# A change to a kernel

A Trainium2 kernel in Tile. Each change is traced through the code before it is run; then its result is given, and at the end why.

## The inputs

From the reference program:

~~~python
D_MODEL = 1024
BATCH = 1
SEQ = 2048
DEPTH = 1
CHUNK = 64
N_MIXERS = 3
N_HEADS = 16
HEAD_DIM = D_MODEL // N_HEADS
Q_BLOCK = 128
SG_CHUNK = 128
SG_WIDTH = D_MODEL
SG_GROUPS = 8
SG_GROUP_DIM = SG_WIDTH // SG_GROUPS
CONV_WIDTH = 31
D_FF = 4 * D_MODEL
N_A = (DEPTH + 2) // N_MIXERS
N_B = (DEPTH + 1) // N_MIXERS
N_C = DEPTH // N_MIXERS
EPS = 1e-6
kernel_name = "chunk_causal_hybrid_fox_gmlp_conformer"
_drawn_inputs = setup_inputs
def setup_inputs(seed: int = 0) -> dict:
    key = jax.random.key(seed)
    ks = iter(jax.random.split(key, 40))
    D = D_MODEL
    def nrm(shape, scale):
        return jax.random.normal(next(ks), shape, jnp.float32) * scale
    def gain(shape):
        return 1.0 + nrm(shape, 0.05)
    return {
        "x": nrm((BATCH, SEQ, D), 1.0),
        "c": nrm((BATCH, D), 1.0),
        "norm_mix": gain((DEPTH, D)),
        "norm_mlp": gain((DEPTH, D)),
        "w_ada": nrm((DEPTH, D, 6 * D), 0.5 * D ** -0.5),
        "b_ada": nrm((DEPTH, 6 * D), 0.02),
        "w_mlp_in": nrm((DEPTH, D, D_FF), D ** -0.5),
        "w_mlp_out": nrm((DEPTH, D_FF, D), D_FF ** -0.5),
        "fox_w_in": nrm((N_A, D, 3 * D + N_HEADS), D ** -0.5),
        "fox_b_f": jax.random.uniform(next(ks), (N_A, N_HEADS), jnp.float32, 1.0, 6.0),
        "fox_q_norm": gain((N_A, HEAD_DIM)),
        "fox_k_norm": gain((N_A, HEAD_DIM)),
        "fox_w_out": nrm((N_A, D, D), D ** -0.5),
        "sg_w_in": nrm((N_B, D, 2 * SG_WIDTH), D ** -0.5),
        "sg_ln_g": gain((N_B, SG_WIDTH)),
        "sg_ln_b": nrm((N_B, SG_WIDTH), 0.02),
        "sg_w_s": nrm((N_B, SG_GROUPS, SG_CHUNK, SG_CHUNK), 0.5 * SG_CHUNK ** -0.5),
        "sg_b_s": 1.0 + nrm((N_B, SG_GROUPS, SG_CHUNK), 0.02),
        "sg_w_out": nrm((N_B, SG_WIDTH, D), SG_WIDTH ** -0.5),
        "cv_w_pw1": nrm((N_C, D, 2 * D), D ** -0.5),
        "cv_b_pw1": nrm((N_C, 2 * D), 0.02),
        "cv_w_dw": nrm((N_C, CONV_WIDTH, D), CONV_WIDTH ** -0.5),
        "cv_b_dw": nrm((N_C, D), 0.02),
        "cv_ln_g": gain((N_C, D)),
        "cv_ln_b": nrm((N_C, D), 0.02),
        "cv_w_pw2": nrm((N_C, D, D), D ** -0.5),
        "cv_b_pw2": nrm((N_C, D), 0.02),
    }
def setup_inputs(seed=0):
    import zlib
    import numpy as np
    out = dict(_drawn_inputs(seed))
    spreads = {}
    factors = {'norm_mix': 7.907, 'fox_q_norm': 8.0, 'fox_k_norm': 8.0, 'norm_mlp': 6.373}
    for name, (base, spread) in spreads.items():
        noise = np.random.default_rng([zlib.crc32(name.encode()), seed]).standard_normal(out[name].shape)
        drawn = base * np.exp(spread * noise) if base else spread * noise
        out[name] = __import__('jax').numpy.asarray(drawn.astype(out[name].dtype))
    for name, factor in factors.items():
        out[name] = (out[name] * factor).astype(out[name].dtype)
    return out
~~~

## The kernel

This version passes the check below. Parts that the changes do not touch are left out, as marked.

~~~python
from contextlib import ExitStack
import concourse.bass as bass
import concourse.tile as tile
from concourse import mybir
from concourse._compat import with_exitstack
F32 = mybir.dt.float32
F32R = mybir.dt.float32r
F16 = mybir.dt.float16
BF16 = mybir.dt.bfloat16
AF = mybir.ActivationFunctionType
ALU = mybir.AluOpType
AX = mybir.AxisListType
PSUM = bass.MemoryType.PSUM
DRAM = bass.MemoryType.DRAM
P = 128
S = 2048
D = 1024
FF = 4096
NH = 16
HD = 64
KB = D // P
NT = S // P
TJ = 512
NJ = S // TJ
RB = TJ // P
NG = NH // 2
NFB = FF // P
EPS = 1e-6
MASK = -1.0e30
PSCALE = 32768.0
PW = 1024
NL, NPH, NPT, NK, NQD = 4, 4, 5, 5, 1
@with_exitstack
def fox_layer(ctx, tc, x, c, norm_mix, norm_mlp, w_ada, b_ada, w_mlp_in, w_mlp_out,
# ... lines 35 to 40 left out
    con = ctx.enter_context(tc.tile_pool(name="con", bufs=1))
    dram = ctx.enter_context(tc.tile_pool(name="dram", bufs=1, space=DRAM))
    hT_d = [dram.tile([P, KB, P], F32, name=f"hT_d{t}") for t in range(NT)]
    nF_d = [dram.tile([NH, TJ], F32, name=f"nF_d{j}") for j in range(NJ)]
    o_d = [[dram.tile([P, P], F32, name=f"o_d{t}_{g}") for g in range(NG)] for t in range(NT)]
    gate_d = dram.tile([2, D], F32, name="gate_d")
    x1_d = [dram.tile([P, D], F32, name=f"x1_d{t}") for t in range(NT)]
    h2_d = [[dram.tile([P, 2, TJ], F32, name=f"h2_d{j}_{k}") for k in range(KB)] for j in range(NJ)]
    ident = con.tile([P, P], F32, name="ident")
# ... lines 50 to 52 left out
    identb = con.tile([P, P], BF16, name="identb")
    nc.vector.tensor_copy(identb, ident)
    maskf = con.tile([P, P], F32, name="maskf")
# ... lines 56 to 58 left out
    maskb = con.tile([P, P], BF16, name="maskb")
    nc.vector.tensor_copy(maskb, maskf)
    ones = con.tile([P, 2], F32, name="ones")
    nc.vector.memset(ones, 1.0)
    bf_bc = con.tile([P, NH], F32, name="bf_bc")
    nc.sync.dma_start(bf_bc, fox_b_f.broadcast_to([P, NH]))
    NR = 8 + 8 + 8 + 48 + 2
    rows = con.tile([P, P], F32, name="rows")
# ... lines 67 to 73 left out
    cols = con.tile([P, NR], F32, name="cols")
    qgain = con.tile([P, 1], F32, name="qgain")
    ones128 = con.tile([P, P], F32, name="ones128")
    nc.vector.memset(ones128, 1.0)
    hs2 = con.tile([P, 2], F32, name="hs2")
    vsc = con.tile([P, NG], F32, name="vsc")
    osc = con.tile([P, NG], F32, name="osc")
    cact = con.tile([P, KB], F32, name="cact")
    modm = con.tile([P, 2, KB], F32, name="modm")
    modf = con.tile([P, 2, KB], F32, name="modf")
    def rstd_of(pool, ss, inv_n, n, nm):
        v = pool.tile([P, n], F32, tag=f"rs_v{n}", name=f"v_{nm}", bufs=2)
        y = pool.tile([P, n], F32, tag=f"rs_y{n}", name=f"y_{nm}", bufs=2)
        t = pool.tile([P, n], F32, tag=f"rs_t{n}", name=f"t_{nm}", bufs=2)
        nc.vector.tensor_scalar(v, ss, inv_n, EPS, op0=ALU.mult, op1=ALU.add)
        nc.scalar.activation(t, v, AF.Ln)
        nc.scalar.activation(y, t, AF.Exp, scale=-0.5)
        nc.vector.tensor_tensor(t, y, y, op=ALU.mult)
        nc.vector.tensor_tensor(t, t, v, op=ALU.mult)
        nc.vector.tensor_scalar(t, t, -0.5, 1.5, op0=ALU.mult, op1=ALU.add)
        nc.vector.tensor_tensor(y, y, t, op=ALU.mult)
        return y
    with ExitStack() as st:
        sb = st.enter_context(tc.tile_pool(name="sb", bufs=2))
        psS = st.enter_context(tc.tile_pool(name="psS", bufs=3, space=PSUM))
        psO = st.enter_context(tc.tile_pool(name="psO", bufs=2, space=PSUM))
        psT = st.enter_context(tc.tile_pool(name="psT", bufs=3, space=PSUM))
        psQ = psT
        def big(nm):
            return sb.tile([P, S], F32, tag="L", name=nm, bufs=NL)
        pt = psT.tile([P, TJ], F32, tag="T", name="ptrows")
        nc.tensor.transpose(pt[:, :NR], rows[:NR, :], ident[:NR, :NR])
        nc.vector.tensor_copy(cols, pt[:, :NR])
        nc.vector.scalar_tensor_tensor(qgain, cols[:, 72:73], 1.0 / 8.0, cols[:, 73:74],
# ... lines 108 to 112 left out
        def ada_acc(sec):
            acc = sb.tile([P, S], F32, tag="L", name=f"acc{sec}", bufs=NL)
            for kb in range(KB):
                wt = big(f"wa{sec}_{kb}")
                nc.sync.dma_start(wt, w_ada[kb * P:(kb + 1) * P, sec * D:(sec + 2) * D])
                if kb == 0:
                    nc.vector.tensor_scalar(acc, wt, cact[:, 0:1], None, op0=ALU.mult)
                else:
                    nc.vector.scalar_tensor_tensor(acc, wt, cact[:, kb:kb + 1], acc,
                                                   op0=ALU.mult, op1=ALU.add)
            return acc
        def ada_cols(acc, off, sec, nm):
            pv = psT.tile([P, TJ], F32, tag="T", name=f"pv{nm}")
            for kb in range(KB):
                nc.tensor.matmul(pv[:, 2 * kb:2 * kb + 2],
                                 lhsT=acc[:, off + kb * P: off + (kb + 1) * P],
                                 rhs=ones, start=True, stop=True)
            v = sb.tile([P, KB], F32, tag="adav", name=f"adav{nm}", bufs=2)
            nc.vector.tensor_tensor(v, pv[:, 0:2 * KB].rearrange("p (k t) -> p k t", t=2)[:, :, 0],
                                    cols[:, 24 + sec * 8:32 + sec * 8], op=ALU.add)
            return v
        def ada_shift_gain(acc, off_sh, off_sc, sec_sh, sec_sc, mod, norm0, nm):
            v = ada_cols(acc, off_sh, sec_sh, nm + "s")
            nc.vector.tensor_copy(mod[:, 0, :], v)
            v = ada_cols(acc, off_sc, sec_sc, nm + "g")
            nc.vector.scalar_tensor_tensor(mod[:, 1, :], v, 1.0, cols[:, norm0:norm0 + 8],
                                           op0=ALU.add, op1=ALU.mult)
        def ada_gate(acc, off, sec, row):
            g = sb.tile([1, D], F32, tag="qk", name=f"gate{row}", bufs=2)
            b = sb.tile([1, D], F32, tag="qk", name=f"gateb{row}", bufs=2)
            nc.sync.dma_start(b, b_ada[:, sec * D:(sec + 1) * D])
            for hf in range(2):
                pg = psT.tile([P, TJ], F32, tag="T", name=f"pg{row}_{hf}")
                nc.tensor.matmul(pg[:1, :], lhsT=ones[:, 0:1],
                                 rhs=acc[:, off + hf * TJ: off + (hf + 1) * TJ],
                                 start=True, stop=True)
                nc.vector.tensor_tensor(g[:, hf * TJ:(hf + 1) * TJ], pg[:1, :],
                                        b[:, hf * TJ:(hf + 1) * TJ], op=ALU.add)
            nc.sync.dma_start(gate_d[row:row + 1, :], g)
        def log_sum(v, dst, nm):
            r = sb.tile([P, 2], F32, tag="lsr", name=f"lsr{nm}", bufs=2)
            nc.vector.tensor_reduce(out=r[:, 0:1], in_=v, axis=AX.X, op=ALU.add)
            nc.vector.tensor_copy(r[:, 1:2], r[:, 0:1])
            pl = psT.tile([P, TJ], F32, tag="T", name=f"pls{nm}")
            nc.tensor.matmul(pl[:, 0:2], lhsT=ones128, rhs=r, start=True, stop=True)
            nc.vector.tensor_scalar(dst, pl[:, 0:2], 2.0, 1.0e-30, op0=ALU.mult, op1=ALU.max)
            nc.scalar.activation(dst, dst, AF.Ln)
        def ada_first():
            acc = ada_acc(0)
            ada_shift_gain(acc, 0, D, 0, 1, modm, 8, "m")
            m2 = sb.tile([P, 2, KB], F32, tag="m2", name="m2", bufs=1)
            nc.vector.tensor_tensor(m2, modm, modm, op=ALU.mult)
            nc.vector.scalar_tensor_tensor(m2[:, 0, :], m2[:, 1, :], float(D), m2[:, 0, :],
                                           op0=ALU.mult, op1=ALU.add)
            log_sum(m2[:, 0, :], hs2, "h")
        def ada_rest():
            acc = ada_acc(2)
            ada_gate(acc, 0, 2, 0)
            v = ada_cols(acc, D, 3, "fs")
            nc.vector.tensor_copy(modf[:, 0, :], v)
            yield
            acc = ada_acc(4)
            v = ada_cols(acc, 0, 4, "fg")
            nc.vector.scalar_tensor_tensor(modf[:, 1, :], v, 1.0, cols[:, 16:24],
                                           op0=ALU.add, op1=ALU.mult)
            ada_gate(acc, D, 5, 1)
            yield
        xn_of = {}
        def norm_load(j):
            ss = sb.tile([P, RB], F32, tag="ss", name=f"ss{j}", bufs=2)
            xs = []
            for t in range(RB):
                xt = sb.tile([P, D], F32, tag=("ph", "pT")[t % 2], name=f"x{j}_{t}", bufs=(NPH, NPT)[t % 2])
                nc.sync.dma_start(xt, x[(j * RB + t) * P:(j * RB + t + 1) * P, :])
                jk = sb.tile([P, D], F32, tag="qk", name=f"jk{j}_{t}", bufs=2)
                nc.scalar.activation(jk, xt, AF.Square, accum_out=ss[:, t:t + 1])
                xs.append(xt)
            rs = rstd_of(sb, ss, 1.0 / D, RB, f"x{j}")
            for t in range(RB):
                nc.vector.tensor_scalar(xs[t], xs[t], rs[:, t:t + 1], None, op0=ALU.mult)
            xn_of[j] = xs
        def norm_transpose(j):
            xs = xn_of.pop(j)
            for kb in range(KB):
                pt = psS.tile([P, TJ], F32, tag="S", name=f"xt{j}_{kb}")
                for t in range(RB):
                    nc.tensor.transpose(pt[:, t * P:(t + 1) * P], xs[t][:, kb * P:(kb + 1) * P], ident)
                ht = sb.tile([P, TJ], F32, tag="F", name=f"ht{j}_{kb}", bufs=10)
                nc.scalar.activation(ht, pt, AF.Identity, scale=modm[:, 1, kb:kb + 1],
                                     bias=modm[:, 0, kb:kb + 1])
                for t in range(RB):
                    nc.sync.dma_start(hT_d[j * RB + t][:, kb, :], ht[:, t * P:(t + 1) * P])
        WN = 3 * P + NH
        wsp = {}
        def load_w(g):
            ts_ = []
            fs = sb.tile([P, KB], F32, tag="fs_", name=f"fs{g}", bufs=2)
            for kb in range(KB):
                wr = sb.tile([P, WN], F32, tag="wr", name=f"wr{g}_{kb}", bufs=2)
                src = w_in[kb * P:(kb + 1) * P, 0:3 * D].rearrange("p (s c) -> p s c", s=3)
                nc.sync.dma_start(wr[:, 0:3 * P].rearrange("p (s c) -> p s c", s=3),
                                  src[:, :, g * P:(g + 1) * P])
                n = 3 * P
                if g == 0:
                    nc.sync.dma_start(wr[:, n:WN], w_in[kb * P:(kb + 1) * P, 3 * D:3 * D + NH])
                    n = WN
                w = sb.tile([P, 2, WN], F32R, tag="w", name=f"w{g}_{kb}", bufs=9)
                nc.scalar.copy(w[:, 0, :n], wr[:, :n])
                nc.gpsimd.tensor_tensor(w[:, 1, :n], wr[:, :n], w[:, 0, :n].bitcast(F32), op=ALU.subtract)
                vj = sb.tile([P, P], F32, tag="vj", name=f"vj{g}_{kb}", bufs=1)
                nc.scalar.activation(vj, wr[:, 2 * P:3 * P], AF.Square, accum_out=fs[:, kb:kb + 1])
                ts_.append(w)
            wsp[g] = ts_
            lw = sb.tile([P, 2], F32, tag="lw", name=f"lw{g}", bufs=2)
            log_sum(fs, lw, f"w{g}")
            nc.vector.tensor_tensor(lw, lw, hs2, op=ALU.add)
            nc.scalar.activation(vsc[:, g:g + 1], lw[:, 0:1], AF.Exp, scale=-0.5)
            nc.vector.tensor_scalar(vsc[:, g:g + 1], vsc[:, g:g + 1], PSCALE, None, op0=ALU.mult)
            nc.vector.reciprocal(osc[:, g:g + 1], vsc[:, g:g + 1])
            nc.vector.tensor_scalar(osc[:, g:g + 1], osc[:, g:g + 1], 1.0 / PSCALE, None, op0=ALU.mult)
        kT, qT, vT, Fb = {}, {}, {}, {}
        carry = [None]
        def forget(j, zt):
            n = RB * NH
            z = zt.rearrange("p a b -> p (a b)")
            def tmp(tag):
                return sb.tile([P, n], F32, tag=tag, name=f"{tag}{j}", bufs=1)
            a, e, s, p = tmp("fa"), tmp("fe"), tmp("fs"), tmp("fp")
            nc.scalar.activation(a, z, AF.Abs)
            nc.scalar.activation(e, a, AF.Exp, scale=-1.0)
            nc.vector.tensor_scalar(a, e, 2.0, None, op0=ALU.add)
            nc.vector.reciprocal(a, a)
            nc.vector.tensor_tensor(s, e, a, op=ALU.mult)
            nc.vector.tensor_tensor(a, s, s, op=ALU.mult)
            nc.vector.tensor_scalar(p, a, 2.0 / 17.0, 2.0 / 15.0, op0=ALU.mult, op1=ALU.add)
            for k in (13, 11, 9, 7, 5, 3, 1):
                nc.vector.tensor_tensor(p, p, a, op=ALU.mult)
                nc.vector.tensor_scalar(p, p, 2.0 / k, None, op0=ALU.add)
            nc.vector.tensor_tensor(p, p, s, op=ALU.mult)
            nc.vector.tensor_scalar(a, z, -1.0, 0.0, op0=ALU.mult, op1=ALU.max)
            nc.vector.tensor_tensor(p, p, a, op=ALU.add)
            pt = psT.tile([P, TJ], F32, tag="T", name=f"pf{j}")
            for t in range(RB):
                nc.tensor.transpose(pt[:NH, t * P:(t + 1) * P], p[:, t * NH:(t + 1) * NH], ident)
            lf = sb.tile([NH, TJ], F32, tag="F", name=f"lf{j}", bufs=10)
            nc.vector.tensor_copy(lf, pt[:NH, :])
            nf = sb.tile([NH, TJ], F32, tag="F", name=f"nf{j}", bufs=10)
            for t in range(RB):
                sl = slice(t * P, (t + 1) * P)
                nc.vector.tensor_tensor_scan(nf[:, sl], lf[:, sl], lf[:, sl], 0.0, ALU.add, ALU.bypass)
                if carry[0] is not None:
                    nc.vector.tensor_scalar(nf[:, sl], nf[:, sl], carry[0], None, op0=ALU.add)
                carry[0] = nf[:, (t + 1) * P - 1:(t + 1) * P]
            nc.sync.dma_start(nF_d[j], nf)
        def load_F(g, j):
            for h in range(2):
                f = sb.tile([P, TJ], F32, tag="F", name=f"F{g}_{h}_{j}", bufs=10)
                nc.sync.dma_start(f, nF_d[j][2 * g + h:2 * g + h + 1, :].broadcast_to([P, TJ]))
                Fb[g, h, j] = f
        split_of = {}
        def split_h(g, i):
            hl = sb.tile([P, KB, P], F32R, tag="hl", name=f"hl{g}_{i}", bufs=3)
            nc.sync.dma_start(hl.bitcast(F32), hT_d[i])
            hh = sb.tile([P, KB, P], F32R, tag="hh", name=f"hh{g}_{i}", bufs=2)
            nc.scalar.copy(hh, hl.bitcast(F32))
            nc.gpsimd.tensor_tensor(hl, hl.bitcast(F32), hh.bitcast(F32), op=ALU.subtract)
            split_of[g, i] = (hh, hl)
        def sweep(g, j):
            n = WN if g == 0 else 3 * P
            qk = sb.tile([P, RB, 2 * P], F32, tag="qk", name=f"qk{g}_{j}", bufs=2)
            vt = sb.tile([P, RB, 2, 2 * HD], F16, tag="v", name=f"v{g}_{j}", bufs=NK)
            if g == 0:
                zt = sb.tile([P, RB, NH], F32, tag="z", name=f"z{j}", bufs=1)
            for t in range(RB):
                if (g, j * RB + t) not in split_of:
                    split_h(g, j * RB + t)
                if t < RB - 1:
                    split_h(g, j * RB + t + 1)
                elif g > 0 and j < NJ - 1:
                    split_h(g, j * RB + t + 1)
                hh, hl = split_of.pop((g, j * RB + t))
                ps = psQ.tile([P, TJ], F32, tag="T", name=f"psq{g}_{j}_{t}")
                for kb in range(KB):
                    w = wsp[g][kb]
                    nc.tensor.matmul(ps[:, :n], lhsT=hh[:, kb, :], rhs=w[:, 0, :n], start=(kb == 0), stop=False)
                    nc.tensor.matmul(ps[:, :n], lhsT=hh[:, kb, :], rhs=w[:, 1, :n], start=False, stop=False)
                    nc.tensor.matmul(ps[:, :n], lhsT=hl[:, kb, :], rhs=w[:, 0, :n], start=False, stop=(kb == KB - 1))
                pv = ps[:, 2 * P:3 * P].rearrange("p (h d) -> p h d", h=2)
                nc.scalar.copy(qk[:, t, :], ps[:, 0:2 * P])
                nc.scalar.activation(vt[:, t, :, 0:HD], pv, AF.Copy, scale=vsc[:, g:g + 1])
                nc.vector.scalar_tensor_tensor(vt[:, t, :, HD:2 * HD], pv, vsc[:, g:g + 1], vt[:, t, :, 0:HD],
                                               op0=ALU.mult, op1=ALU.subtract)
                if g == 0:
                    nc.vector.tensor_tensor(zt[:, t, :], ps[:, 3 * P:WN], bf_bc, op=ALU.add)
                yield
            if g == 0:
                forget(j, zt)
                load_F(0, j)
            vT[g, j] = vt
            ng = RB * 4
            def dup(nm):
                return sb.tile([P, RB, 2, 2, HD], F32, tag="qd", name=f"{nm}{g}_{j}", bufs=NQD)
            sq = dup("sq").rearrange("p a b c d -> p (a b c d)")
            qkf = qk.rearrange("p t n -> p (t n)")
            nc.gpsimd.tensor_tensor(sq, qkf, qkf, op=ALU.mult)
            ss = sb.tile([P, ng], F32, tag="ssq", name=f"ssq{g}_{j}", bufs=2)
            nc.vector.tensor_reduce(out=ss, in_=sq.rearrange("p (a d) -> p a d", d=HD), axis=AX.X, op=ALU.add)
            rs = rstd_of(sb, ss, 1.0 / HD, ng, f"q{g}_{j}").rearrange("p (t a) -> p t a", a=4)
            yield
            qt = sb.tile([P, 2, 2, TJ], F32R, tag="q", name=f"qT{g}_{j}", bufs=2)
            kt = sb.tile([P, 2, TJ], F32R, tag="k", name=f"kT{g}_{j}", bufs=NK)
            qk4 = qk.rearrange("p t (a d) -> p t a d", d=HD)
            for a in range(4):
                h = a % 2
                if h == 0:
                    qd = dup("qd" if a == 0 else "kd")
                    for hh_ in range(2):
                        nc.gpsimd.tensor_tensor(
                            qd[:, :, hh_], qk4[:, :, a + hh_, :].unsqueeze(2).to_broadcast([P, RB, 2, HD]),
                            rs[:, :, a + hh_].unsqueeze(2).unsqueeze(3).to_broadcast([P, RB, 2, HD]), op=ALU.mult)
                pt = psT.tile([P, TJ], F32, tag="T", name=f"pqk{g}_{j}_{a}")
                for t in range(RB):
                    nc.tensor.transpose(pt[:, t * P:(t + 1) * P],
                                        qd[:, t, h, :, :].rearrange("p b d -> p (b d)"), ident)
                if a < 2:
                    nc.scalar.activation(qt[:, h, 0, :], pt, AF.Copy, scale=qgain)
                    nc.vector.scalar_tensor_tensor(qt[:, h, 1, :], pt, qgain, qt[:, h, 0, :].bitcast(F32),
                                                   op0=ALU.mult, op1=ALU.subtract)
                else:
                    nc.scalar.copy(kt[:, h, :], pt)
                    nc.vector.tensor_tensor(kt[HD:P, h, :], pt[HD:P, :], kt[HD:P, h, :].bitcast(F32),
                                            op=ALU.subtract)
            qT[g, j] = qt
            kT[g, j] = kt
            yield
        def att_scores(g, i):
            j, rb = divmod(i, RB)
            W = (i + 1) * P
            q = qT[g, j]
            qs = slice(rb * P, (rb + 1) * P)
            L = [big(f"L{g}_{i}_{h}") for h in range(2)]
            mx = [sb.tile([P, NJ], F32, tag="mx", name=f"mx{g}_{i}_{h}", bufs=6) for h in range(2)]
            for cch in range(j + 1):
                w = min(TJ, W - cch * TJ)
                k = kT[g, cch]
                sp = [psS.tile([P, TJ], F32, tag="S", name=f"S{g}_{i}_{cch}_{h}") for h in range(2)]
                last = cch == j
                for h in range(2):
                    for n in range(2):
                        nc.tensor.matmul(sp[h][:, :w], lhsT=q[:, h, n, qs], rhs=k[:, h, :w],
                                         start=(n == 0), stop=(n == 1 and not last))
                if last:
                    for h in range(2):
                        nc.tensor.matmul(sp[h][:, w - P:w], lhsT=identb, rhs=maskb, start=False, stop=True)
                for h in range(2):
                    nc.vector.tensor_tensor_reduce(
                        out=L[h][:, cch * TJ:cch * TJ + w], in0=sp[h][:, :w], in1=Fb[g, h, cch][:, :w],
                        scale=1.0, scalar=-3.0e38, op0=ALU.add, op1=ALU.max, accum_out=mx[h][:, cch:cch + 1])
            hp = []
            st_ = sb.tile([P, 6], F32, tag="st", name=f"st{g}_{i}", bufs=5)
            for h in range(2):
                nc.vector.tensor_reduce(out=st_[:, h:h + 1], in_=mx[h][:, :j + 1], axis=AX.X, op=ALU.max, negate=True)
                nc.scalar.activation(L[h][:, :W], L[h][:, :W], AF.Exp, bias=st_[:, h:h + 1], scale=1.0,
                                     accum_out=st_[:, 2 + h:3 + h])
                pts = []
                for s0 in range(0, W, PW):
                    w = min(PW, W - s0)
                    ph = sb.tile([P, 2 * PW], F16, tag="ph", name=f"ph{g}_{i}_{h}_{s0}", bufs=NPH)
                    nc.scalar.activation(ph[:, :w], L[h][:, s0:s0 + w], AF.Copy, scale=PSCALE)
                    nc.vector.scalar_tensor_tensor(ph[:, w:2 * w], L[h][:, s0:s0 + w], PSCALE, ph[:, :w],
                                                   op0=ALU.mult, op1=ALU.subtract)
                    pT = sb.tile([P, 2 * PW // P, P], F16, tag="pT", name=f"pT{g}_{i}_{h}_{s0}", bufs=NPT)
                    nc.sync.dma_start_transpose(pT[:, :2 * w // P, :], ph[:, :2 * w])
                    pts.append(pT)
                hp.append(pts)
            return st_, hp
        def att_values(g, i, res):
            st, hp = res
            nb = i + 1
            po = psO.tile([P, 2, P], F32, tag="O", name=f"po{g}_{i}")
            for h in range(2):
                for b in range(nb):
                    v = vT[g, b // RB][:, b % RB, h, :]
                    pT, bb = hp[h][b * P // PW], b % (PW // P)
                    nw = min(PW // P, nb - b + bb)
                    nc.tensor.matmul(po[:, h, :], lhsT=pT[:, bb, :], rhs=v, start=(b == 0), stop=False)
                    nc.tensor.matmul(po[:, h, 0:HD], lhsT=pT[:, nw + bb, :], rhs=v[:, 0:HD],
                                     start=False, stop=(b == nb - 1))
            nc.vector.reciprocal(st[:, 4:6], st[:, 2:4])
            ot = sb.tile([P, 2, HD], F32, tag="ot", name=f"ot{g}_{i}", bufs=3)
            nc.vector.tensor_reduce(out=ot, in_=po.rearrange("p h (b d) -> p h d b", b=2), axis=AX.X, op=ALU.add)
            nc.gpsimd.tensor_tensor(ot, ot, st[:, 4:6].unsqueeze(2).to_broadcast([P, 2, HD]), op=ALU.mult)
            nc.sync.dma_start(o_d[i][g], ot.rearrange("p h d -> p (h d)"))
        pend = []
        def attend(g, j):
            for i in range(j * RB, (j + 1) * RB):
                r = att_scores(g, i)
                yield
                if pend:
                    att_values(*pend.pop())
                pend.append((g, i, r))
                yield
        def merge(*gens):
            gens = [(list_len, gen) for list_len, gen in gens]
            done = [0] * len(gens)
            live = [True] * len(gens)
            while any(live):
                k = min((q for q in range(len(gens)) if live[q]), key=lambda q: (done[q] + 1) / gens[q][0])
                try:
                    next(gens[k][1])
                    done[k] += 1
                except StopIteration:
                    live[k] = False
        def chain(*gens):
            for g_ in gens:
                yield from g_
        ada_first()
        norm_load(0)
        load_w(0)
        norm_transpose(0)
        def first_sweeps(j):
            norm_load(j)
            norm_transpose(j)
            yield from sweep(0, j)
        merge((6, sweep(0, 0)))
        merge((6, first_sweeps(1)))
        rest = ada_rest()
        merge((16, chain(attend(0, 0), attend(0, 1))), (6, first_sweeps(2)), (2, rest))
        merge((8, attend(0, 2)), (6, first_sweeps(3)))
        for g in range(NG):
            nx = g + 1
            if nx < NG:
                load_w(nx)
                load_F(nx, 0)
                merge((8, attend(g, 3)), (6, sweep(nx, 0)))
                for j in range(3):
                    load_F(nx, j + 1)
                    merge((8, attend(nx, j)), (6, sweep(nx, j + 1)))
            else:
                for _ in attend(g, 3):
                    pass
        att_values(*pend.pop())
    with ExitStack() as st:
        sb = st.enter_context(tc.tile_pool(name="sb2", bufs=2))
        psT = st.enter_context(tc.tile_pool(name="psT2", bufs=4, space=PSUM))
        psY = st.enter_context(tc.tile_pool(name="psY", bufs=4, space=PSUM))
        gm = sb.tile([P, D], F32, name="gm", bufs=1)
        nc.sync.dma_start(gm, gate_d[0:1, :].broadcast_to([P, D]))
        wo = []
        for kb in range(KB):
            wr = sb.tile([P, D], F32, tag="wor", name=f"wor{kb}", bufs=3)
            nc.sync.dma_start(wr, w_out[kb * P:(kb + 1) * P, :])
            w = sb.tile([P, 2, D], F32R, tag="wo", name=f"wo{kb}", bufs=KB)
# ... lines 466 to 469 left out
        for j in range(NJ):
            ss = sb.tile([P, RB], F32, tag="ss", name=f"ss2_{j}", bufs=2)
            xs = []
            for t in range(RB):
                i = j * RB + t
                ot = sb.tile([P, D], F32, tag="o", name=f"o2_{i}", bufs=3)
                for g in range(NG):
                    nc.sync.dma_start(ot[:, g * P:(g + 1) * P], o_d[i][g])
                xt = sb.tile([P, D], F32, tag="x", name=f"x2_{i}", bufs=6)
                nc.sync.dma_start(xt, x[i * P:(i + 1) * P, :])
                oT = sb.tile([P, 2, KB, P], F32R, tag="oT", name=f"oT{i}", bufs=3)
                for hf in range(2):
                    pt = psT.tile([P, TJ], F32, tag="T", name=f"pot{i}_{hf}")
# ... lines 483 to 489 left out
                for hf in range(2):
                    cs = slice(hf * TJ, (hf + 1) * TJ)
                    py = psY.tile([P, TJ], F32, tag="Y", name=f"py{i}_{hf}")
# ... lines 493 to 496 left out
                    ty = sb.tile([P, TJ], F32, tag="ty", name=f"ty{i}_{hf}", bufs=2)
# ... lines 498 to 500 left out
                jk = sb.tile([P, D], F32, tag="junk", name=f"jk2_{i}", bufs=1)
# ... lines 502 to 505 left out
            for t in range(RB):
                n_ = sb.tile([P, D], F32, tag="xn", name=f"xn{j}_{t}", bufs=5)
                nc.vector.tensor_scalar(n_, xs[t], rs[:, t:t + 1], None, op0=ALU.mult)
                xn.append(n_)
            for kb in range(KB):
                pt = psT.tile([P, TJ], F32, tag="T", name=f"xt2_{j}_{kb}")
                for t in range(RB):
                    nc.tensor.transpose(pt[:, t * P:(t + 1) * P], xn[t][:, kb * P:(kb + 1) * P], ident)
                hf_ = sb.tile([P, TJ], F32, tag="h2", name=f"h2_{j}_{kb}", bufs=2)
                nc.scalar.activation(hf_, pt, AF.Identity, scale=modf[:, 1, kb:kb + 1], bias=modf[:, 0, kb:kb + 1])
                r = sb.tile([P, 2, TJ], F32R, tag="h2r", name=f"h2r{j}_{kb}", bufs=2)
# ... lines 517 to 519 left out
    with ExitStack() as st:
        sb = st.enter_context(tc.tile_pool(name="sb3", bufs=2))
        psU = st.enter_context(tc.tile_pool(name="psU", bufs=3, space=PSUM))
        psY = st.enter_context(tc.tile_pool(name="psY3", bufs=5, space=PSUM))
        gf = sb.tile([P, D], F32, name="gf", bufs=1)
        nc.sync.dma_start(gf, gate_d[1:2, :].broadcast_to([P, D]))
        CB = 4
        NCH = NFB // CB
        for j in range(NJ):
            hT = []
            for kb in range(KB):
                r = sb.tile([P, 2, TJ], F32R, tag="hT", name=f"m_h{j}_{kb}", bufs=10)
                nc.sync.dma_start(r.bitcast(F32), h2_d[j][kb])
                hT.append(r)
            ya = sb.tile([P, RB, D], F32, tag="ya", name=f"ya{j}", bufs=2)
            for ch in range(NCH):
                aT, w2s = [], []
                for b in range(CB):
                    fb = ch * CB + b
                    wr = sb.tile([P, KB, P], F32, tag="wr", name=f"w1r{j}_{fb}", bufs=4)
                    nc.sync.dma_start(wr, w1[:, fb * P:(fb + 1) * P].rearrange("(k p) f -> p k f", p=P))
                    w = sb.tile([P, 2, KB, P], F32R, tag="w1", name=f"w1_{j}_{fb}", bufs=3)
                    nc.scalar.copy(w[:, 0], wr)
                    nc.vector.tensor_tensor(w[:, 1], wr, w[:, 0].bitcast(F32), op=ALU.subtract)
                    pu = psU.tile([P, TJ], F32, tag="U", name=f"pu{j}_{fb}")
# ... lines 545 to 548 left out
                    rl = sb.tile([P, TJ], F32, tag="rl", name=f"rl{j}_{fb}", bufs=2)
                    nc.scalar.activation(rl, pu, AF.Relu)
                    nc.gpsimd.tensor_tensor(rl, rl, rl, op=ALU.mult)
                    a = sb.tile([P, 2, TJ], F32R, tag="a", name=f"a{j}_{fb}", bufs=8)
# ... lines 553 to 555 left out
                    wr2 = sb.tile([P, D], F32, tag="wr", name=f"w2r{j}_{fb}", bufs=4)
                    nc.sync.dma_start(wr2, w2[fb * P:(fb + 1) * P, :])
                    w_ = sb.tile([P, 2, D], F32R, tag="w2", name=f"w2_{j}_{fb}", bufs=5)
# ... lines 559 to 561 left out
                for t in range(RB):
                    tsl = slice(t * P, (t + 1) * P)
                    if ch == NCH - 1:
                        x1 = sb.tile([P, D], F32, tag="x1", name=f"m_x1{j}_{t}", bufs=2)
                        nc.sync.dma_start(x1, x1_d[j * RB + t])
                    for hf in range(2):
                        cs = slice(hf * TJ, (hf + 1) * TJ)
                        py = psY.tile([P, TJ], F32, tag="Y", name=f"my{j}_{ch}_{t}_{hf}")
# ... lines 570 to 581 left out
_INS = ["x", "c", "norm_mix", "norm_mlp", "w_ada", "b_ada", "w_mlp_in", "w_mlp_out",
        "fox_w_in", "fox_b_f", "fox_q_norm", "fox_k_norm", "fox_w_out"]
_OUTS = [((1, 2048, 1024), "float32")]
def kernel(**inputs):
# ... lines 586 to 592 left out
    for name in _INS:
        a = _np.ascontiguousarray(inputs[name])
        arrays[f"in_{name}_dram"] = a
        args.append(nc.dram_tensor(f"in_{name}_dram", a.shape, _mybir.dt.from_np(a.dtype), kind="ExternalInput").ap())
    for i, (shape, dtype) in enumerate(_OUTS):
        dt = _mybir.dt.from_np(_np.dtype(dtype))
        args.append(nc.dram_tensor(f"out_{i}_dram", shape, dt, kind="ExternalOutput").ap())
# ... lines 600 to 605 left out
~~~

## The check

Each version is built for the chip and then run in the instruction-level simulator with its race detector on. The run must end, and the outputs must be finite and agree with the reference within bounds. A version can fail by a data race, a semaphore race, a deadlock, NaN or inf, wrong values, a read of memory that it has not written, or a refusal by the build. The simulator fills memory that was never written with NaN and refuses most reads of bytes that still belong to an earlier tile. Tile gives a tile its slot at its first write; tiles of one tag take their slots in the order in which the code first writes them, while other ready work may be reordered; a deadlock over slots is found when the kernel is built.

## Change 1, to the kernel above

~~~diff
--- before.py
+++ after.py
@@ -29,7 +29,8 @@
 MASK = -1.0e30
 PSCALE = 32768.0
 PW = 1024
-NL, NPH, NPT, NK, NQD = 4, 4, 5, 5, 1
+NL, NPH, NPT, NK, NQD = 3, 3, 6, 6, 1
+AHEAD, LEAD, LAG_S, LAG_L = 1, 0.5, 4, 2
 @with_exitstack
 def fox_layer(ctx, tc, x, c, norm_mix, norm_mlp, w_ada, b_ada, w_mlp_in, w_mlp_out,
               fox_w_in, fox_b_f, fox_q_norm, fox_k_norm, fox_w_out, out):
@@ -277,38 +278,8 @@
             nc.scalar.copy(hh, hl.bitcast(F32))
             nc.gpsimd.tensor_tensor(hl, hl.bitcast(F32), hh.bitcast(F32), op=ALU.subtract)
             split_of[g, i] = (hh, hl)
-        def sweep(g, j):
-            n = WN if g == 0 else 3 * P
-            qk = sb.tile([P, RB, 2 * P], F32, tag="qk", name=f"qk{g}_{j}", bufs=2)
-            vt = sb.tile([P, RB, 2, 2 * HD], F16, tag="v", name=f"v{g}_{j}", bufs=NK)
-            if g == 0:
-                zt = sb.tile([P, RB, NH], F32, tag="z", name=f"z{j}", bufs=1)
-            for t in range(RB):
-                if (g, j * RB + t) not in split_of:
-                    split_h(g, j * RB + t)
-                if t < RB - 1:
-                    split_h(g, j * RB + t + 1)
-                elif g > 0 and j < NJ - 1:
-                    split_h(g, j * RB + t + 1)
-                hh, hl = split_of.pop((g, j * RB + t))
-                ps = psQ.tile([P, TJ], F32, tag="T", name=f"psq{g}_{j}_{t}")
-                for kb in range(KB):
-                    w = wsp[g][kb]
-                    nc.tensor.matmul(ps[:, :n], lhsT=hh[:, kb, :], rhs=w[:, 0, :n], start=(kb == 0), stop=False)
-                    nc.tensor.matmul(ps[:, :n], lhsT=hh[:, kb, :], rhs=w[:, 1, :n], start=False, stop=False)
-                    nc.tensor.matmul(ps[:, :n], lhsT=hl[:, kb, :], rhs=w[:, 0, :n], start=False, stop=(kb == KB - 1))
-                pv = ps[:, 2 * P:3 * P].rearrange("p (h d) -> p h d", h=2)
-                nc.scalar.copy(qk[:, t, :], ps[:, 0:2 * P])
-                nc.scalar.activation(vt[:, t, :, 0:HD], pv, AF.Copy, scale=vsc[:, g:g + 1])
-                nc.vector.scalar_tensor_tensor(vt[:, t, :, HD:2 * HD], pv, vsc[:, g:g + 1], vt[:, t, :, 0:HD],
-                                               op0=ALU.mult, op1=ALU.subtract)
-                if g == 0:
-                    nc.vector.tensor_tensor(zt[:, t, :], ps[:, 3 * P:WN], bf_bc, op=ALU.add)
-                yield
-            if g == 0:
-                forget(j, zt)
-                load_F(0, j)
-            vT[g, j] = vt
+        done = set()
+        def sweep_norm(g, j, qk):
             ng = RB * 4
             def dup(nm):
                 return sb.tile([P, RB, 2, 2, HD], F32, tag="qd", name=f"{nm}{g}_{j}", bufs=NQD)
@@ -318,10 +289,10 @@
             ss = sb.tile([P, ng], F32, tag="ssq", name=f"ssq{g}_{j}", bufs=2)
             nc.vector.tensor_reduce(out=ss, in_=sq.rearrange("p (a d) -> p a d", d=HD), axis=AX.X, op=ALU.add)
             rs = rstd_of(sb, ss, 1.0 / HD, ng, f"q{g}_{j}").rearrange("p (t a) -> p t a", a=4)
-            yield
             qt = sb.tile([P, 2, 2, TJ], F32R, tag="q", name=f"qT{g}_{j}", bufs=2)
             kt = sb.tile([P, 2, TJ], F32R, tag="k", name=f"kT{g}_{j}", bufs=NK)
             qk4 = qk.rearrange("p t (a d) -> p t a d", d=HD)
+            yield
             for a in range(4):
                 h = a % 2
                 if h == 0:
@@ -330,6 +301,7 @@
                         nc.gpsimd.tensor_tensor(
                             qd[:, :, hh_], qk4[:, :, a + hh_, :].unsqueeze(2).to_broadcast([P, RB, 2, HD]),
                             rs[:, :, a + hh_].unsqueeze(2).unsqueeze(3).to_broadcast([P, RB, 2, HD]), op=ALU.mult)
+                    yield
                 pt = psT.tile([P, TJ], F32, tag="T", name=f"pqk{g}_{j}_{a}")
                 for t in range(RB):
                     nc.tensor.transpose(pt[:, t * P:(t + 1) * P],
@@ -344,114 +316,163 @@
                                             op=ALU.subtract)
             qT[g, j] = qt
             kT[g, j] = kt
-            yield
-        def att_scores(g, i):
+            done.add((g, j))
+        tail = []
+        def run_tail():
+            if tail and next(tail[0], None) is None and tail[0].gi_frame is None:
+                tail.pop(0)
+        def sweep(g, j):
+            n = WN if g == 0 else 3 * P
+            qk = sb.tile([P, RB, 2 * P], F32, tag="qk", name=f"qk{g}_{j}", bufs=2)
+            vt = sb.tile([P, RB, 2, 2 * HD], F16, tag="v", name=f"v{g}_{j}", bufs=NK)
+            vT[g, j] = vt
+            if g == 0:
+                zt = sb.tile([P, RB, NH], F32, tag="z", name=f"z{j}", bufs=1)
+            else:
+                load_F(g, j)
+            for t in range(RB):
+                nxt = g * NT + j * RB + t + AHEAD
+                if j == NJ - 1 and t == 1 and g + 1 < NG:
+                    load_w(g + 1)
+                if nxt < NG * NT and (nxt >= NT or nxt < (j + 1) * RB):
+                    split_h(nxt // NT, nxt % NT)
+                if (g, j * RB + t) not in split_of:
+                    split_h(g, j * RB + t)
+                hh, hl = split_of.pop((g, j * RB + t))
+                ps = psQ.tile([P, TJ], F32, tag="T", name=f"psq{g}_{j}_{t}")
+                for kb in range(KB):
+                    w = wsp[g][kb]
+                    nc.tensor.matmul(ps[:, :n], lhsT=hh[:, kb, :], rhs=w[:, 0, :n], start=(kb == 0), stop=False)
+                    nc.tensor.matmul(ps[:, :n], lhsT=hh[:, kb, :], rhs=w[:, 1, :n], start=False, stop=False)
+                    nc.tensor.matmul(ps[:, :n], lhsT=hl[:, kb, :], rhs=w[:, 0, :n], start=False, stop=(kb == KB - 1))
+                    if kb % 2 == 1 and kb < KB - 1:
+                        yield
+                pv = ps[:, 2 * P:3 * P].rearrange("p (h d) -> p h d", h=2)
+                nc.scalar.copy(qk[:, t, :], ps[:, 0:2 * P])
+                nc.scalar.activation(vt[:, t, :, 0:HD], pv, AF.Copy, scale=vsc[:, g:g + 1])
+                nc.vector.scalar_tensor_tensor(vt[:, t, :, HD:2 * HD], pv, vsc[:, g:g + 1], vt[:, t, :, 0:HD],
+                                               op0=ALU.mult, op1=ALU.subtract)
+                if g == 0:
+                    nc.vector.tensor_tensor(zt[:, t, :], ps[:, 3 * P:WN], bf_bc, op=ALU.add)
+                yield
+            if g == 0:
+                forget(j, zt)
+                load_F(0, j)
+            tail.append(sweep_norm(g, j, qk))
+            run_tail()
+        def sweeps():
+            for g in range(NG):
+                for j in range(NJ):
+                    if g == 0:
+                        norm_transpose(j)
+                        if j + 1 < NJ:
+                            norm_load(j + 1)
+                    n = 0
+                    for _ in sweep(g, j):
+                        n += 1
+                        if n % 2 == 0:
+                            run_tail()
+                        yield 1.0 / (NJ * RB * 4)
+        def att_scores(g, i, h, st):
             j, rb = divmod(i, RB)
             W = (i + 1) * P
             q = qT[g, j]
             qs = slice(rb * P, (rb + 1) * P)
-            L = [big(f"L{g}_{i}_{h}") for h in range(2)]
-            mx = [sb.tile([P, NJ], F32, tag="mx", name=f"mx{g}_{i}_{h}", bufs=6) for h in range(2)]
+            L = big(f"L{g}_{i}_{h}")
+            mx = sb.tile([P, NJ], F32, tag="mx", name=f"mx{g}_{i}_{h}", bufs=6)
             for cch in range(j + 1):
                 w = min(TJ, W - cch * TJ)
                 k = kT[g, cch]
-                sp = [psS.tile([P, TJ], F32, tag="S", name=f"S{g}_{i}_{cch}_{h}") for h in range(2)]
                 last = cch == j
-                for h in range(2):
-                    for n in range(2):
-                        nc.tensor.matmul(sp[h][:, :w], lhsT=q[:, h, n, qs], rhs=k[:, h, :w],
-                                         start=(n == 0), stop=(n == 1 and not last))
+                sp = psS.tile([P, TJ], F32, tag="S", name=f"S{g}_{i}_{cch}_{h}")
+                for n in range(2):
+                    nc.tensor.matmul(sp[:, :w], lhsT=q[:, h, n, qs], rhs=k[:, h, :w],
+                                     start=(n == 0), stop=(n == 1 and not last))
                 if last:
+                    nc.tensor.matmul(sp[:, w - P:w], lhsT=identb, rhs=maskb, start=False, stop=True)
+                nc.vector.tensor_tensor_reduce(
+                    out=L[:, cch * TJ:cch * TJ + w], in0=sp[:, :w], in1=Fb[g, h, cch][:, :w],
+                    scale=1.0, scalar=-3.0e38, op0=ALU.add, op1=ALU.max, accum_out=mx[:, cch:cch + 1])
+            nc.vector.tensor_reduce(out=st[:, h:h + 1], in_=mx[:, :j + 1], axis=AX.X, op=ALU.max, negate=True)
+            return L
+        def att_exp(g, i, h, st, L):
+            W = (i + 1) * P
+            nc.scalar.activation(L[:, :W], L[:, :W], AF.Exp, bias=st[:, h:h + 1], scale=1.0,
+                                 accum_out=st[:, 2 + h:3 + h])
+            phs = []
+            for s0 in range(0, W, PW):
+                w = min(PW, W - s0)
+                ph = sb.tile([P, 2 * PW], F16, tag="ph", name=f"ph{g}_{i}_{h}_{s0}", bufs=NPH)
+                nc.scalar.activation(ph[:, :w], L[:, s0:s0 + w], AF.Copy, scale=PSCALE)
+                phs.append(ph)
+            return phs
+        def att_transpose(g, i, h, L, phs):
+            W = (i + 1) * P
+            pts = []
+            for n, ph in enumerate(phs):
+                s0 = n * PW
+                w = min(PW, W - s0)
+                nc.vector.scalar_tensor_tensor(ph[:, w:2 * w], L[:, s0:s0 + w], PSCALE, ph[:, :w],
+                                               op0=ALU.mult, op1=ALU.subtract)
+                pT = sb.tile([P, 2 * PW // P, P], F16, tag="pT", name=f"pT{g}_{i}_{h}_{s0}", bufs=NPT)
+                nc.sync.dma_start_transpose(pT[:, :2 * w // P, :], ph[:, :2 * w])
+                pts.append(pT)
+            return pts
+        po_of = {}
+        def att_values(g, i, h, st, pts):
+            nb = i + 1
+            if h == 0:
+                po_of[g, i] = psO.tile([P, 2, P], F32, tag="O", name=f"po{g}_{i}")
+            po = po_of[g, i]
+            for b in range(nb):
+                v = vT[g, b // RB][:, b % RB, h, :]
+                pT, bb = pts[b * P // PW], b % (PW // P)
+                nw = min(PW // P, nb - b + bb)
+                nc.tensor.matmul(po[:, h, :], lhsT=pT[:, bb, :], rhs=v, start=(b == 0), stop=False)
+                nc.tensor.matmul(po[:, h, 0:HD], lhsT=pT[:, nw + bb, :], rhs=v[:, 0:HD],
+                                 start=False, stop=(b == nb - 1))
+            if h == 1:
+                nc.vector.reciprocal(st[:, 4:6], st[:, 2:4])
+                ot = sb.tile([P, 2, HD], F32, tag="ot", name=f"ot{g}_{i}", bufs=3)
+                nc.vector.tensor_reduce(out=ot, in_=po.rearrange("p h (b d) -> p h d b", b=2), axis=AX.X, op=ALU.add)
+                nc.gpsimd.tensor_tensor(ot, ot, st[:, 4:6].unsqueeze(2).to_broadcast([P, 2, HD]), op=ALU.mult)
+                nc.sync.dma_start(o_d[i][g], ot.rearrange("p h d -> p (h d)"))
+                del po_of[g, i]
+        def attention():
+            prev, late = None, []
+            per = [16.0 + 34.0 * (i + 1) for i in range(NT)]
+            tot = 2.0 * sum(per)
+            for g in range(NG):
+                for i in range(NT):
+                    st_ = sb.tile([P, 6], F32, tag="st", name=f"st{g}_{i}", bufs=6)
                     for h in range(2):
-                        nc.tensor.matmul(sp[h][:, w - P:w], lhsT=identb, rhs=maskb, start=False, stop=True)
-                for h in range(2):
-                    nc.vector.tensor_tensor_reduce(
-                        out=L[h][:, cch * TJ:cch * TJ + w], in0=sp[h][:, :w], in1=Fb[g, h, cch][:, :w],
-                        scale=1.0, scalar=-3.0e38, op0=ALU.add, op1=ALU.max, accum_out=mx[h][:, cch:cch + 1])
-            hp = []
-            st_ = sb.tile([P, 6], F32, tag="st", name=f"st{g}_{i}", bufs=5)
-            for h in range(2):
-                nc.vector.tensor_reduce(out=st_[:, h:h + 1], in_=mx[h][:, :j + 1], axis=AX.X, op=ALU.max, negate=True)
-                nc.scalar.activation(L[h][:, :W], L[h][:, :W], AF.Exp, bias=st_[:, h:h + 1], scale=1.0,
-                                     accum_out=st_[:, 2 + h:3 + h])
-                pts = []
-                for s0 in range(0, W, PW):
-                    w = min(PW, W - s0)
-                    ph = sb.tile([P, 2 * PW], F16, tag="ph", name=f"ph{g}_{i}_{h}_{s0}", bufs=NPH)
-                    nc.scalar.activation(ph[:, :w], L[h][:, s0:s0 + w], AF.Copy, scale=PSCALE)
-                    nc.vector.scalar_tensor_tensor(ph[:, w:2 * w], L[h][:, s0:s0 + w], PSCALE, ph[:, :w],
-                                                   op0=ALU.mult, op1=ALU.subtract)
-                    pT = sb.tile([P, 2 * PW // P, P], F16, tag="pT", name=f"pT{g}_{i}_{h}_{s0}", bufs=NPT)
-                    nc.sync.dma_start_transpose(pT[:, :2 * w // P, :], ph[:, :2 * w])
-                    pts.append(pT)
-                hp.append(pts)
-            return st_, hp
-        def att_values(g, i, res):
-            st, hp = res
-            nb = i + 1
-            po = psO.tile([P, 2, P], F32, tag="O", name=f"po{g}_{i}")
-            for h in range(2):
-                for b in range(nb):
-                    v = vT[g, b // RB][:, b % RB, h, :]
-                    pT, bb = hp[h][b * P // PW], b % (PW // P)
-                    nw = min(PW // P, nb - b + bb)
-                    nc.tensor.matmul(po[:, h, :], lhsT=pT[:, bb, :], rhs=v, start=(b == 0), stop=False)
-                    nc.tensor.matmul(po[:, h, 0:HD], lhsT=pT[:, nw + bb, :], rhs=v[:, 0:HD],
-                                     start=False, stop=(b == nb - 1))
-            nc.vector.reciprocal(st[:, 4:6], st[:, 2:4])
-            ot = sb.tile([P, 2, HD], F32, tag="ot", name=f"ot{g}_{i}", bufs=3)
-            nc.vector.tensor_reduce(out=ot, in_=po.rearrange("p h (b d) -> p h d b", b=2), axis=AX.X, op=ALU.add)
-            nc.gpsimd.tensor_tensor(ot, ot, st[:, 4:6].unsqueeze(2).to_broadcast([P, 2, HD]), op=ALU.mult)
-            nc.sync.dma_start(o_d[i][g], ot.rearrange("p h d -> p (h d)"))
-        pend = []
-        def attend(g, j):
-            for i in range(j * RB, (j + 1) * RB):
-                r = att_scores(g, i)
-                yield
-                if pend:
-                    att_values(*pend.pop())
-                pend.append((g, i, r))
-                yield
-        def merge(*gens):
-            gens = [(list_len, gen) for list_len, gen in gens]
-            done = [0] * len(gens)
-            live = [True] * len(gens)
-            while any(live):
-                k = min((q for q in range(len(gens)) if live[q]), key=lambda q: (done[q] + 1) / gens[q][0])
-                try:
-                    next(gens[k][1])
-                    done[k] += 1
-                except StopIteration:
-                    live[k] = False
-        def chain(*gens):
-            for g_ in gens:
-                yield from g_
+                        yield (g, i // RB), per[i] / tot
+                        L = att_scores(g, i, h, st_)
+                        if prev is not None:
+                            late.append((*prev[:4], att_transpose(*prev[:3], *prev[4:])))
+                        prev = (g, i, h, st_, L, att_exp(g, i, h, st_, L))
+                        while len(late) > (LAG_S if i < 8 else LAG_L):
+                            att_values(*late.pop(0))
+            late.append((*prev[:4], att_transpose(*prev[:3], *prev[4:])))
+            while late:
+                att_values(*late.pop(0))
+        norm_load(0)
         ada_first()
-        norm_load(0)
         load_w(0)
-        norm_transpose(0)
-        def first_sweeps(j):
-            norm_load(j)
-            norm_transpose(j)
-            yield from sweep(0, j)
-        merge((6, sweep(0, 0)))
-        merge((6, first_sweeps(1)))
         rest = ada_rest()
-        merge((16, chain(attend(0, 0), attend(0, 1))), (6, first_sweeps(2)), (2, rest))
-        merge((8, attend(0, 2)), (6, first_sweeps(3)))
-        for g in range(NG):
-            nx = g + 1
-            if nx < NG:
-                load_w(nx)
-                load_F(nx, 0)
-                merge((8, attend(g, 3)), (6, sweep(nx, 0)))
-                for j in range(3):
-                    load_F(nx, j + 1)
-                    merge((8, attend(nx, j)), (6, sweep(nx, j + 1)))
-            else:
-                for _ in attend(g, 3):
-                    pass
-        att_values(*pend.pop())
+        sw, p_sw, p_att = sweeps(), 0.0, 0.0
+        for need, dp in attention():
+            while need not in done or p_sw < p_att + LEAD:
+                d = next(sw, None)
+                if d is None:
+                    while tail:
+                        run_tail()
+                    p_sw = 1.0e9
+                else:
+                    p_sw += d
+            p_att += dp
+            if need == (0, 1):
+                next(rest, None)
     with ExitStack() as st:
         sb = st.enter_context(tc.tile_pool(name="sb2", bufs=2))
         psT = st.enter_context(tc.tile_pool(name="psT2", bufs=4, space=PSUM))
~~~

### Trace

1. Hunks in order.
- Constants: `NL` 4→3 (tag L), `NPH` 4→3 (ph), `NPT` 5→6 (pT), `NK` 5→6 (k and v). New scalars are `AHEAD, LEAD, LAG_S, LAG_L = 1, 0.5, 4, 2`.
- The front of `sweep` moves. `sweep_norm` keeps the sq/qd/q/k part, with yields after `rs`, after each `qd` pair, and a `done.add`.
- `run_tail`, a `sweep` with mid-`kb` yields, and `sweeps` are new. `load_w(g+1)` and `load_F(g, j)` move into the sweep.
- Attention is split per head into `att_scores`, `att_exp`, `att_transpose`, `att_values`, with lags. Tags are L, mx, S, ph, pT, O, ot and st (5→6).
- The driver replaces `merge`. `rest` advances with `if need == (0, 1): next(rest, None)`, touching tags L, T, qk, adav.

2. Space. L loses 8 KiB, ph loses 4 KiB, pT gains 4 KiB, k gains 4 KiB, v gains 4·2·128·2 = 2 KiB, and st gains bytes. The pool shrinks by about 2 KiB, so space closes.

3. Progress units. A sweep yields 3 mid-`kb` times plus once per `t`, so 16 times. Each is worth `1.0 / (NJ * RB * 4)` = 1/64, so one group is 1.0. Attention's `per` sums to 16·16 + 34·136 = 4880 with `tot` = 9760, also 1.0 per group. Cumulative ends of j are 404/4880 = 0.0828, 0.277, 0.583 and 1.0.

4. Does `run_tail` complete each tail? `next` returns None on every yield, and `gi_frame is None` holds only when exhausted. Calls are: #1 norm, #2 first `qd`, #3 a=0,1 and second `qd`, #4 a=2,3 and `done`. Call #1 comes at the end of the sweep, #2 to #4 at n = 2, 4, 6 of the next sweep. The final tail is drained by `while tail: run_tail()`. This closes.

5. Tag q, `bufs=2`: is a q written before its predecessor's readers are issued? q(0,2) is first written near p_sw 0.81, attention near 0.31; q(0,0) ended at 0.083. q(1,1) comes near 1.56, attention near 1.06; q(0,3) ended at 1.0. This closes.

6. Tags k and v, six slots: v(1,2) reuses v(0,0). Its first write is in the call made when p_sw is 1.547, so attention is past 1.047. The last reader, values of (0,15,1), runs under `LAG_S` at (1,2,0), p_att 1.0275. That is earlier in the code, so v closes; k is written later still.

7. Tag F, ten slots: F(1,1) is asked for at p_sw 1.25, attention near 0.75, while F(0,0) is read until i = 15. It waits, but scores (0,13..15) need no later F tile, and other ready work may go past. No cycle.

8. Values: po is first written at h = 0 and finished at h = 1. The `start` at h = 1 clears written-bits for the whole bank, as the Trainium skill's PSUM page states. By then head 0's group is complete and only bits, not data, are cleared. This closes.

9. The `rest` hook. First call: need (0,1) comes at i = 4, h = 0, and `while need not in done` pulls the sweep. (0,1)'s tail starts in call 33, which also starts sweep (0,2); `done` for (0,1) is added at n = 6, call 38. At n = 4 (call 36), `nc.scalar.copy(qk[:, t, :], ps[:, 0:2 * P])` had already first-written qk(0,2), t = 0. So tag qk (`bufs=2`) holds qk(0,2), one quarter filled; qk(0,1) is finished.

10. L during that call: L(0,3,1) is live because its `att_transpose` follows the next scores. wt0, then acc, makes three; wt1 reuses wt0's slot. Then acc is read by gate and column matmuls. Three slots suffice.

11. `ada_gate(acc, 0, 2, 0)`: the first writes on qk are b (DMA), taking the slot of qk(0,1), then g. b is read by the `tensor_tensor` that writes g, so it cannot leave first. g row 0 therefore waits for qk(0,2), whose release needs t = 1, 2, 3 and then the tail's GpSimd reads. Meanwhile pg0_0 and pg0_1 are written by matmuls needing only `ones` and acc. They occupy two T slots, since their only readers write g.

12. Is that alone a hang? T has three slots. ps(0,2,1) is mid-way and completes, freeing its slot. The pv of `ada_cols` passes through it. Were ps(0,2,2) next, one rotating slot would carry sweep (0,2) and `forget`. Whether the first call alone survives is left open.

13. Second call: how much sweep code lies between? At (4, h=1), p_att = 0.0828 + 186/9760 = 0.1019, so the target is 0.6019. p_sw is 38/64 = 0.59375; one call makes it 39/64 = 0.6094 and the loop stops. That call ends at n = 7, the `kb` = 5 yield of t = 1. The hook then runs `next(rest, None)` again, because it fires on every (i, h) with need (0,1).

14. Slots: pg0_0 and pg0_1 are held as above. After ps(0,2,1), pv fs and pv fg pass, pg1_0 takes the third. Its reader writes g row 1, behind g row 0 and b row 1 on qk. pg1_1 has no slot, and ps(0,2,2) stands behind it.

15. The cycle: pg0_0, pg0_1 and pg1_0 wait for g row 0 (and, behind it, g row 1); g row 0 waits for qk(0,2); qk(0,2) needs ps(0,2,2); ps(0,2,2) waits on T behind pg1_1. Can reordering break it? Only by first-writing ps(0,2,2) ahead of pg1_1 within a tag, which the stated order excludes. b row 0 also cannot leave, since its readers write g.

16. Does the unchanged kernel meet the same cycle? There `merge` gave `(2, rest)` its first step at weight 1/2 and its second at 1.0, when sweep (0,2)'s six weighted steps and sixteen attention yields are issued or nearly so, since ties go to the earlier generators. The two gates were then separated by the whole sweep and its tail, so step 12's single rotating slot was enough. The count agrees with a passing base.

17. Remaining places: ph holds two x tiles of `norm_load(3)` plus one live ph for i < 8; `norm_transpose(3)` comes at p_sw 0.75, before i = 8. On pT, two x tiles plus up to five waiting pT can exceed six, but the oldest values do not depend on the newest pT, so it only stalls.

18. Weighing. The steps of tags L, q, k, v, F, ph and pT close or merely stall. The T/qk cycle comes from fixed code order with exact counts and holds on every schedule that keeps first writes in order. It is forecast to be found when the kernel is built, as a deadlock over slots, before any value can be compared.

Verdict before the run: it deadlocks (chance of passing: 7 in 100).

### Result

The version deadlocked.

~~~text
DeadlockException: Deadlock detected!
Tile w1_1_2136 (needed by I-2137, InstTensorCopy from kernel.py::221) is waiting for a slot of tag 'w' of pool 'sb' (bufs=9); all of that tag's slots are held by w0_0_407, w0_1_415, w0_2_423, w0_3_431, w0_4_439, w0_5_447, w0_6_455, w0_7_463, w1_0_2129.
Tile wr1_3_2148 (needed by I-2149, InstDMACopy from kernel.py::214) is waiting for a slot of tag 'wr' of pool 'sb' (bufs=2); all of that tag's slots are held by wr1_1_2134, wr1_2_2141.
Tile gate0_1527 (needed by I-1532, InstTensorTensor from kernel.py::150) is waiting for a slot of tag 'qk' of pool 'sb' (bufs=2); all of that tag's slots are held by gateb0_1528, qk0_2_1291.
Tile pg1_1_1625 (needed by I-1626, InstMatmult from kernel.py::147) is waiting for a slot of tag 'T' of pool 'psT' (bufs=3); all of that tag's slots are held by pg0_0_1530, pg0_1_1533, pg1_0_1622.
Tile xt3_3_2009 (needed by I-2010, InstMatmult from kernel.py::200) is waiting for a slot of tag 'S' of pool 'psS' (bufs=3); all of that tag's slots are held by xt3_0_1976, xt3_1_1987, xt3_2_1998.
If the tiles on a line above must be live at the same time, raise bufs= for their tag or give some of them another tag.
  line 621, in kernel: with _tile.TileContext(nc) as tc:
~~~

## Trying a fix

Steps 11 to 15 found the message's qk and T lines: gate0 waits behind gateb0 and qk0_2, while pg0_0, pg0_1 and pg1_0 fill T and pg1_1 waits. The w and wr lines show a second cycle that the trace missed. `load_w(g + 1)` runs at t == 1 of the last sweep. Tile w1_1 needs a slot of w0_0 to w0_7, which the matmuls of t = 1 to 3 still read; wr1_3 waits behind it. `log_sum` reads all eight columns of fs, and its T tile precedes ps(0,3,1) in code. The change moved both calls. The xt3_3 line on S likely follows from the stalled sweep (0,2). A repair must run both gates before any qk tile is live; it can run `load_w` after the last sweep matmul. A separate gate tag would cost 8 KiB.

~~~diff
--- before.py
+++ after.py
@@ -333,6 +333,4 @@
             for t in range(RB):
                 nxt = g * NT + j * RB + t + AHEAD
-                if j == NJ - 1 and t == 1 and g + 1 < NG:
-                    load_w(g + 1)
                 if nxt < NG * NT and (nxt >= NT or nxt < (j + 1) * RB):
                     split_h(nxt // NT, nxt % NT)
@@ -359,4 +357,6 @@
                 forget(j, zt)
                 load_F(0, j)
+            if j == NJ - 1 and g + 1 < NG:
+                load_w(g + 1)
             tail.append(sweep_norm(g, j, qk))
             run_tail()
@@ -460,5 +460,6 @@
         ada_first()
         load_w(0)
-        rest = ada_rest()
+        for _ in ada_rest():
+            pass
         sw, p_sw, p_att = sweeps(), 0.0, 0.0
         for need, dp in attention():
@@ -472,6 +473,4 @@
                     p_sw += d
             p_att += dp
-            if need == (0, 1):
-                next(rest, None)
     with ExitStack() as st:
         sb = st.enter_context(tc.tile_pool(name="sb2", bufs=2))
~~~

At the gates only finished jk tiles precede on qk, and L carries two wt tiles beside acc, so three slots do. At `load_w` every reader of the old w tiles is earlier in code, so pls no longer blocks a sweep. No tile grows. On pT, seven tiles may be asked of six slots at a group's start, but the oldest `att_values` needs none of the new ones. Remaining risk is a race or slot order in code never yet run. Chance of passing: 84 in 100.

The patched version passed the check.

The pass confirms that the four hunks together cure the deadlock; none was tested alone, and the patched version was not run on a chip. "The w and wr lines show a second cycle" says too much: the stalled sweep (0, 2) would also leave those lines, and the T tile of `log_sum` is not among the printed waits. "A repair must run both gates before any qk tile is live" is too strict, since the passing kernel ran its first gate with qk(0,2) live. The pT count is one short: at (1, 1, 0) the code has asked for eight tiles before `att_values` of (0, 14, 1), two for each of (0, 14, 1), (0, 15, 0) and (0, 15, 1) and one for each of (1, 0, 0) and (1, 0, 1). The oldest values still need none of the new ones. The patch gives up the interleaving of `ada_rest` with attention and of `load_w` with the last sweep.

## Why change 1 failed

The rule comes from the check's text: tiles of one tag are first written in code order. Before the change, `merge` issued three of sweep (0, 2)'s four row tiles before the first gate and the rest before the second, so the unfinished qk tile could still finish. After it, the hook put both gates inside the second row tile of sweep (0, 2), so pg1_1 stood on `T` ahead of the last two row tiles, which qk0_2 needs before it can be released to gate0.

The same rule gives the second fault, read from the code and not isolated by a run. A tile on `T` may not stand ahead of matmuls whose completion its own inputs need. `log_sum` needs a column of `fs` from each of the eight new `wr` tiles. `wr` has two slots, each freed only after its copy into a `w` tile, and `w` has nine slots, eight of them held by the old blocks until the last row tile's matmuls. The passing kernel called `load_w(nx)` only after the code of the whole sweep of the old weights, so those slots could be released first.

On a chip. The build stops while the instructions are being ordered, so no program exists and nothing reaches a chip.

The trace in hindsight. Steps 11, 14 and 15 decided the first cycle, and the message bears them out. Step 16 is false where it says the gates were "separated by the whole sweep and its tail". With weights 6 and 2, keys 1/6, 2/6 and 3/6 run before rest's 1/2, so three of four row tiles came before the first gate. Of the row tiles only the fourth lay between, with `forget` and the tail. Step 1 names the move of `load_w(g+1)` into the sweep, but no step counts tag `w` or the T tile of `log_sum`, so the trace missed that order. Step 12, whether the first call alone survives, was not run. The failing run agrees with step 15 that reordering does not break the cycle.

To carry over. When interleaved generators are rescheduled, or a call is moved into one, list the first writes of each shared tag in the new code order, and check that no tile that must be finished waits behind a tile whose inputs need its own slot, or a slot that it keeps from release, on another tag, or behind tiles whose readers need such a slot and that hold every slot of its tag.
